# A change to a kernel

A Trainium2 kernel in Tile for eight cores. Each change is traced through the code before it is run; then its result is given, and at the end why.

## The inputs

From the reference program:

~~~python
D_MODEL = 1024
BATCH = 1
SEQ = 1024
DEPTH = 1
MEM_LEN = 256
D_MIX = D_MODEL
D_SGU = D_MIX // 2
SGU_HEADS = 4
SGU_HEAD_DIM = D_SGU // SGU_HEADS
CHUNK = 128
D_RWKV = D_MIX - D_SGU
RWKV_HEAD_DIM = 64
RWKV_HEADS = D_RWKV // RWKV_HEAD_DIM
DECAY_LORA = 64
ICL_LORA = 64
C_SGU = 3 * D_SGU
C_RWKV = 4 * D_RWKV + DECAY_LORA + ICL_LORA
C_IN = C_SGU + C_RWKV
XATTN_HEADS = 4
XATTN_HEAD_DIM = D_MODEL // XATTN_HEADS
RMS_EPS = 1e-6
LN_EPS = 1e-5
GN_EPS = 64e-5
kernel_name = 'hybrid_sgu_rwkv7_memxattn'
_first_inputs = setup_float32
~~~

The reference program's inputs, by name, type and shape, before any split over the cores:

~~~text
x: bfloat16 [1, 1024, 1024]
mem: bfloat16 [1, 256, 1024]
ln_mix_g: bfloat16 [1, 1024]
w_in: bfloat16 [1, 1024, 3712]
sgu_ln_g: bfloat16 [1, 512]
sgu_ln_b: bfloat16 [1, 512]
sgu_ws: bfloat16 [1, 4, 128, 128]
sgu_bs: bfloat16 [1, 4, 128]
sgu_out_g: bfloat16 [1, 512]
rw_mu: bfloat16 [1, 2176]
rw_w0: bfloat16 [1, 512]
rw_w2: bfloat16 [1, 64, 512]
rw_a0: bfloat16 [1, 512]
rw_a2: bfloat16 [1, 64, 512]
rw_k_k: bfloat16 [1, 512]
rw_k_a: bfloat16 [1, 512]
rw_r_k: bfloat16 [1, 8, 64]
rw_gn_g: bfloat16 [1, 512]
rw_gn_b: bfloat16 [1, 512]
w_out: bfloat16 [1, 1024, 1024]
ln_x_g: bfloat16 [1, 1024]
ln_mem_g: bfloat16 [1, 1024]
w_q: bfloat16 [1, 1024, 1024]
w_kv: bfloat16 [1, 1024, 2048]
w_o: bfloat16 [1, 1024, 1024]
ln_f_g: bfloat16 [1024]
~~~

## The kernel

This version passes the check below. Parts that the changes do not touch are left out, as marked.

~~~python
import ml_dtypes
import numpy as np
import concourse.bass as bass
import concourse.tile as tile
from concourse import mybir
from concourse.replica_groups import get_cc_xor_peer_info
F32 = mybir.dt.float32
BF = mybir.dt.bfloat16
AF = mybir.ActivationFunctionType
ALU = mybir.AluOpType
AX = mybir.AxisListType
GROUP = [list(range(8))]
LEVELS = [1, 2, 4, 8, 16, 32, 64]
E05 = float(np.exp(-0.5))
def input_shard_spec():
    return {}
def _consts():
    r = np.arange(128)
    ident = np.eye(128)
    blk = (r[:, None] // 64 == r[None, :] // 64).astype(np.float64)
    su = (r[:, None] < r[None, :]).astype(np.float64)
    iu = (r[:, None] <= r[None, :]).astype(np.float64)
# ... lines 23 to 34 left out
def kernel(tc, ins, outs, dbg=None):
# ... lines 36 to 40 left out
    V, S, G, PE = nc.vector, nc.scalar, nc.gpsimd, nc.tensor
    mm = PE.matmul
# ... lines 43 to 48 left out
    ):
        def ps(dt=F32, n=512):
            return psp.tile([128, n], dt, name="psbank", tag="psbank")
        def pb_(dt=F32, n=512):
            return psb.tile([128, n], dt, name="bgbank", tag="bgbank")
        def pm_(dt=F32, n=512):
            return psm.tile([128, n], dt, name="mdbank", tag="mdbank")
        def later(n):
            return tc.high_priority(offset=-n)
        MID, BG = 1500, 6000
        def T(shape, dt, name, tag=None):
            return sb.tile(shape, dt, name=name, tag=tag or name)
        def W(shape, dt, name, tag, bufs=2):
            return wk.tile(shape, dt, name=name, tag=tag, bufs=bufs)
        def bc(ap, n):
            return ap.unsqueeze(2).to_broadcast([ap.shape[0], ap.shape[1], n])
        f4 = lambda t: t[:].rearrange("p a t -> p (a t)")
        g4 = lambda t: t.rearrange("p h t -> p (h t)")
        nhalf = T([128, 8], F32, "nhalf")
        V.memset(nhalf[:], -0.5)
        ones = T([128, 128], F32, "ones")
        V.memset(ones[:], 1.0)
        warm = pm_()
        for i in range(8):
            mm(warm[:, 0:128], ones[:], ones[:], start=True, stop=True)
        def rsq(out, in_, eps, n=1, op=ALU.add):
            V.tensor_scalar(out, in_, eps, None, op0=op)
            G.tensor_tensor(out, out, nhalf[:, 0:n], op=ALU.pow)
        cb = T([128, cb_np.shape[1]], BF, "cb")
        pid = nc.sync.partition_id()
        xt = T([128, 1024], BF, "xt")
        nc.sync.dma_start(xt[:], ins["x"][0, bass.ds(pid * 128, 128), :])
        nc.sync.dma_start(cb[:, 0:128], cb_d[:, 0:128])
        xhT = T([128, 8], BF, "xhT")
        with nc.allow_non_contiguous_dma("halo row, transposed"):
            nc.sync.dma_start(xhT[:], ins["x"][0, bass.ds((pid * 128 + 1023) % 1024, 1), :].rearrange("o (k p) -> p (o k)", p=128))
        pm = T([128, 1], F32, "pm")
        nc.sync.dma_start(pm[:], pm_d[bass.ds(pid, 1), :, :].rearrange("o p f -> (o p) f"))
        identb = cb[:, 0:128]
        lmask = [cb[:, 128 * (1 + i):128 * (2 + i)] for i in range(7)]
        trilb = cb[:, 1024:1152]
        vcol = {}
        def vecs(name, items, engs):
            n_all = sum(n for _, _, n in items)
            vr = T([n_all, 128], BF, "vr" + name)
            row = 0
            for j, (nm, key, n) in enumerate(items):
                src = ins[key]
                if len(src.shape) == 3:
                    src = src.rearrange("o a b -> o (a b)")
                engs[j % len(engs)].dma_start(vr[row:row + n, :], src[0, :].rearrange("(a b) -> a b", b=128))
                vcol[nm] = (name, row, n)
                row += n
            return vr
        vra = vecs("a", [("mix", "ln_mix_g", 8), ("mu", "rw_mu", 17), ("w0", "rw_w0", 4), ("a0", "rw_a0", 4), ("kk", "rw_k_k", 4), ("ka", "rw_k_a", 4)],
                   [nc.scalar, nc.gpsimd])
        wv = ins["w_in"][0].rearrange("(k p) n -> p k n", p=128)
        wt = {}
        wt["lora"] = T([128, 8, 128], BF, "w_lora")[:]
        for nm in ("k", "v", "r", "sv", "su", "g"):
            wt[nm] = T([128, 8, 512], BF, "w_" + nm)[:]
        sgm = T([128, 6144], BF, "sgm", "KVr")
        wt["sg"] = sgm[:, 0:4096].rearrange("p (k n) -> p k n", k=8)
        mhi = sgm[:, 4096:6144].rearrange("p (k t) -> p k t", k=8)
        def loadw(nm, c0, n):
            nc.sync.dma_start(wt[nm], wv[:, :, c0:c0 + n])
        cf = T([128, cf_np.shape[1]], F32, "cf")
        nc.sync.dma_start(cf[:, 0:256], cf_d[:, 0:256])
        nc.sync.dma_start(wt["lora"], wv[:, :, 3584:3712])
        nc.sync.dma_start(wt["k"][:, :, 0:256], wv[:, :, 2048:2304])
        nc.sync.dma_start(wt["k"][:, :, 256:512], wv[:, :, 2304:2560])
        w2a2 = T([128, 512], BF, "w2a2", "vhi")
        nc.sync.dma_start(w2a2[0:64, :], ins["rw_w2"][0])
        nc.sync.dma_start(w2a2[64:128, :], ins["rw_a2"][0])
        nc.sync.dma_start(cf[:, 256:], cf_d[:, 256:])
        nc.sync.dma_start(cb[:, 128:], cb_d[:, 128:])
        identf, blk = cf[:, 0:128], cf[:, 128:256]
        mask2 = cf[:, 256:512]
        slf = cf[:, 512:640]
        selE, selO = cf[:, 640:704], cf[:, 704:768]
        i2 = cf[:, 768:832]
        loadw("r", 1536, 512)
        loadw("v", 2560, 512)
        vrb = vecs("b", [("rk", "rw_r_k", 4), ("gng", "rw_gn_g", 4), ("gnb", "rw_gn_b", 4), ("outg", "sgu_out_g", 4),
                         ("lnx", "ln_x_g", 8), ("lnm", "ln_mem_g", 8), ("bs", "sgu_bs", 4)], [nc.sync])
        memt = T([128, 2, 1024], BF, "memt")
        nc.sync.dma_start(memt[:], ins["mem"][0].rearrange("(m p) d -> p m d", p=128))
        loadw("sv", 512, 512)
        lngb = T([128, 2, 512], BF, "lngb")
        nc.sync.dma_start(lngb[:, 0], ins["sgu_ln_g"][0:1, :].to_broadcast([128, 512]))
        nc.sync.dma_start(lngb[:, 1], ins["sgu_ln_b"][0:1, :].to_broadcast([128, 512]))
        loadw("su", 0, 512)
        ws = T([128, 4, 128], BF, "ws")
        nc.sync.dma_start(ws[:], ins["sgu_ws"][0].rearrange("h t s -> t h s"))
        loadw("g", 3072, 512)
        loadw("sg", 1024, 512)
        vcs = {}
        def vcols(vr, name, pt):
            n = vr.shape[0]
            PE.transpose(pt[:, 0:n], vr[0:n, :], identb[0:n, 0:n])
            vcs[name] = T([128, n], F32, "vc" + name)
            V.tensor_copy(vcs[name][:], pt[:, 0:n])
        def col(nm, i=None):
            b, r0, n = vcol[nm]
            if i is None:
                return vcs[b][:, r0:r0 + n]
            return vcs[b][:, r0 + i:r0 + i + 1]
        thl = T([128, 2, 2, 128], BF, "thl", "vlo")
        c = T([128, 4, 130], F32, "c")
        xhi = T([128, 8, 130], BF, "xhi")
        xlo = T([128, 8, 130], BF, "xlo")
        ms = T([128, 3], F32, "ms")
        hs1 = T([128, 1], F32, "hs1")
        r2 = T([128, 2], F32, "r2")
        hg = T([128, 8], F32, "hg")
        scr = W([128, 1024], BF, "scr", "t512")
        hscr = T([128, 8], F32, "hscr")
        hr = T([128, 1], F32, "hr")
        rbx = T([128, 130], F32, "rbx")
        mu1 = T([128, 17], F32, "mu1")
        lo_t = T([128, 128], F32, "lo_t", "KV")
        ET = mybir.EngineType
        MN = T([128, 8, 128], F32, "MN")
        def shift(dest, p, m):
            z = W([128, 130], F32, "z", "z", bufs=3)
            V.tensor_tensor(z[:, 0:129], p, rbx[:, 0:129], op=ALU.mult)
            S.activation(dest, z[:, 1:129], AF.Copy, scale=mu1[:, m:m + 1])
            V.scalar_tensor_tensor(dest, z[:, 0:128], col("mu", m), dest, op0=ALU.mult, op1=ALU.add)
        with tc.manual_schedule(engines={ET.PE, ET.DVE, ET.Activation, ET.Pool}):
            G.memset(thl[:], 0.0)
            G.memset(c[:, :, 0:1], 0.0)
            for j in range(2):
                cs = slice(512 * j, 512 * j + 512)
                S.activation(scr[:, cs], xt[:, cs], AF.Square, scale=1.0 / 32.0, accum_out=ms[:, j:j + 1])
            px = [ps(BF, 1024), ps(BF, 1024)]
            for j in range(2):
                for k in range(4):
                    PE.transpose(px[j][:, k * 128:(k + 1) * 128], xt[:, (4 * j + k) * 128:(4 * j + k + 1) * 128], identb)
            V.scalar_tensor_tensor(hscr[:], xhT[:], 1.0 / 1024.0, xhT[:], op0=ALU.mult, op1=ALU.mult, accum_out=hs1[:])
            vcols(vra, "a", ps(BF, 1024))
            ph = ps()
            mm(ph[:, 0:1], ones[:], hs1[:], start=True, stop=True)
            warm = pm_()
            for i in range(6):
                mm(warm[:, 0:128], ones[:], ones[:], start=True, stop=True)
            V.tensor_scalar(r2[:, 0:1], ms[:, 0:1], ms[:, 1:2], 1e-6, op0=ALU.add, op1=ALU.add)
            V.tensor_scalar(r2[:, 1:2], ph[:, 0:1], 1e-6, None, op0=ALU.add)
            G.tensor_tensor(hg[:], xhT[:], col("mix"), op=ALU.mult)
            G.tensor_tensor(hg[:], hg[:], pm[:].to_broadcast([128, 8]), op=ALU.mult)
            G.tensor_copy(xhi[:, :, 0:1], hg[:].unsqueeze(2))
            G.tensor_tensor(xlo[:, :, 0:1], hg[:].unsqueeze(2), xhi[:, :, 0:1], op=ALU.subtract)
            G.tensor_tensor(r2[:], r2[:], nhalf[:, 0:2], op=ALU.pow)
            rstd = r2[:, 0:1]
            for k in range(8):
                pv = px[k // 4][:, k % 4 * 128:k % 4 * 128 + 128]
                S.activation(xhi[:, k, 1:129], pv, AF.Copy, scale=col("mix", k))
                V.scalar_tensor_tensor(xlo[:, k, 1:129], pv, col("mix", k), xhi[:, k, 1:129], op0=ALU.mult, op1=ALU.subtract)
            dgx = W([128, 128], F32, "dgx", "z", bufs=3)
            G.tensor_tensor(dgx[:], identf, rstd.to_broadcast([128, 128]), op=ALU.mult)
            G.tensor_copy(rbx[:, 0:1], r2[:, 1:2])
            G.tensor_scalar(hr[:], rstd, 0.5, None, op0=ALU.mult)
            p = ps()
            for k in range(8):
                mm(p[:, 0:129], wt["lora"][:, k, :], xhi[:, k, 0:129], start=(k == 0), stop=False)
            pr_ = ps()
            mm(pr_[:, 0:128], ones[:], dgx[:], start=True, stop=True)
            S.copy(rbx[:, 1:129], pr_[:, 0:128])
            for k in range(8):
                mm(p[:, 0:129], wt["lora"][:, k, :], xlo[:, k, 0:129], start=False, stop=(k == 7))
            V.tensor_scalar(mu1[:], col("mu"), -1.0, 1.0, op0=ALU.mult, op1=ALU.add)
            G.memset(MN[0:64, :, 64:128], 0.0)
            G.tensor_copy(MN[64:128, :, 0:64], identf[64:128, 64:128].unsqueeze(1).to_broadcast([64, 8, 64]))
            shift(lo_t[:], p[:, 0:129], 16)
        def zgroup(w, c0, n, mu0, dests, alloc):
            p = alloc()
            for a in range(n):
                o = p[:, a * 129:(a + 1) * 129]
                for k in range(8):
                    lw = wt[w][:, k, c0 + a * 128:c0 + (a + 1) * 128]
                    mm(o, lw, xhi[:, k, 0:129], start=(k == 0), stop=False)
                    mm(o, lw, xlo[:, k, 0:129], start=False, stop=(k == 7))
            for a in range(n):
                shift(dests[a], p[:, a * 129:a * 129 + 129], mu0 + a)
        kT = T([128, 4, 128], F32, "kT")
        rT = T([128, 4, 128], F32, "rT")
        vT = T([128, 4, 128], F32, "vT")
        gT = T([128, 4, 128], F32, "gT")
# ... lines 236 to 238 left out
        AR = T([128, 4, 2, 128], F32, "AR")
        Bt = T([128, 4, 128], F32, "Bt")
        Kt = T([128, 4, 128], F32, "Kt")
        Nb = T([128, 8, 128], BF, "Nb")
        hv = [slice(0, 2), slice(2, 4)]
        f2 = lambda t, g: t[:, 2 * g:2 * g + 2].rearrange("p a t -> p (a t)")
        ET = mybir.EngineType
        env = {}
        def a2a(dst, src):
            with tc.collective(replica_groups=GROUP, shared_outs=[dst], sems=1) as cc:
                inc = cc.remote_dma_broadcast_einops(dst, src, remote_sem=cc.sems[0], rearrange="R p S f -> S p R f")
                cc.wait_inc(cc.sems[0], inc, acquire=[dst])
        def allgather(dst, src):
            with tc.collective(replica_groups=GROUP, shared_outs=[dst], sems=1) as cc:
                inc = cc.remote_dma_broadcast_einops(dst, src, remote_sem=cc.sems[0], repeat="R p f -> S p R f")
                cc.wait_inc(cc.sems[0], inc, acquire=[dst])
        class Line:
            def __init__(self):
                self.todo, self.due = [], []
            def add(self, body, post=None, us=0.53):
                self.todo.append((body, post, us))
            def ready(self):
                return self.due or (self.todo and (self.todo[0][0] is not None or env.get("solved")))
            def run(self):
                if self.due:
                    self.due.pop(0)()
                if self.todo:
# ... lines 266 to 271 left out
                    if post is not None:
                        self.due.append(post)
                    return us
                return 0.0
            def flush(self):
                while self.todo or self.due:
                    self.run()
        mid, bg = Line(), Line()
        turn = [0]
        def alt(*a):
            turn[0] ^= 1
            return (pm_ if turn[0] else pb_)(*a)
        def need(key):
            while not env.get(key):
                bg.run()
        def fill(us):
            while us > 0.2 and (mid.ready() or bg.ready()):
                us -= (mid if mid.ready() else bg).run()
        def ksq(g):
            sq = W([128, 2, 128], F32, "sq", "t512")
            V.tensor_tensor(kkr[:, hv[g]], kT[:, hv[g]], bc(col("kk")[:, hv[g]], 128), op=ALU.mult)
            V.tensor_tensor(sq[:], kkr[:, hv[g]], kkr[:, hv[g]], op=ALU.mult)
            return sq
        def hsum(sq_, n, eps, op, alloc):
            p = alloc()
            for i in range(n):
                mm(p[:, 2 * i:2 * i + 2], sq_[:, i], blk[:, 0:128:64], start=True, stop=True)
            r8 = W([128, 2 * n], F32, "r8", "r8")
            rsq(r8[:], p[:, 0:2 * n], eps, 2 * n, op)
            rx = W([128, 2 * n, 64], F32, "rx", "t512")
            V.tensor_copy(rx[:], bc(r8[:], 64))
            return rx
        def hexp(rx, n, alloc):
            p = alloc()
            for i in range(n):
                PE.transpose(p[:, i * 128:(i + 1) * 128], rx[:, 2 * i:2 * i + 2, :].rearrange("p a d -> p (a d)"), identf)
            return p
        def ztile(line, w, a, mu0, dest, alloc, parts=2):
            n = 8 // parts
            def make(q):
                def body():
                    if q == 0:
                        env[w, a] = alloc()
                    p = env[w, a]
                    for k in range(n * q, n * q + n):
                        lw_ = wt[w][:, k, a * 128:(a + 1) * 128]
                        mm(p[:, 0:129], lw_, xhi[:, k, 0:129], start=(k == 0), stop=False)
                        mm(p[:, 0:129], lw_, xlo[:, k, 0:129], start=False, stop=(k == 7))
                return body
            def post():
                shift(dest[:, a], env[w, a][:, 0:129], mu0 + a)
            for q in range(parts):
                line.add(make(q), post if q == parts - 1 else None, 1.06 / parts)
        AT = T([128, 8, 4, 128], F32, "AT")
        R = T([128, 8, 128], F32, "R")
        Rb = T([128, 8, 128], BF, "Rb")
        k2 = T([128, 4, 128], F32, "k2")
        cen = T([128, 128], F32, "cen")
        with tc.manual_schedule(engines={ET.PE}):
            tanw = T([64, 128], F32, "tanw")
            S.activation(tanw[:], lo_t[0:64, :], AF.Tanh)
            S.copy(thl[64:128, 1, 0], lo_t[64:128, :])
            S.copy(thl[0:64, 0, 0], tanw[:])
            V.tensor_tensor(thl[64:128, 1, 1], lo_t[64:128, :], thl[64:128, 1, 0], op=ALU.subtract)
            V.tensor_tensor(thl[0:64, 0, 1], tanw[:], thl[0:64, 0, 0], op=ALU.subtract)
            zgroup("k", 0, 2, 4, [kT[:, 0], kT[:, 1]], ps)
            sq0 = ksq(0)
            hb = T([128, 8], F32, "hb")
            V.tensor_scalar_mul(hb[:, 0:4], col("w0"), 0.5)
            V.tensor_scalar_mul(hb[:, 4:8], col("a0"), 0.5)
            th = []
            for j in range(2):
                p = ps()
                for i in range(4):
                    o = p[:, i * 128:(i + 1) * 128]
                    mm(o, w2a2[:, i * 128:(i + 1) * 128], thl[:, j, 0], start=True, stop=False)
                    mm(o, w2a2[:, i * 128:(i + 1) * 128], thl[:, j, 1], start=False, stop=True)
                t = T([128, 4, 128], F32, "th%d" % j)
                for i in range(4):
                    S.activation(t[:, i], p[:, i * 128:(i + 1) * 128], AF.Tanh, scale=0.5, bias=hb[:, 4 * j + i:4 * j + i + 1])
                th.append(t)
            zgroup("k", 256, 2, 6, [kT[:, 2], kT[:, 3]], ps)
            sq1 = ksq(1)
            KE = 0.5 * E05
            cm = T([128, 4], F32, "cm")
            ncm = T([128, 4], F32, "ncm")
# ... lines 358 to 360 left out
            for g in range(2):
# ... lines 362 to 365 left out
                for i in (2 * g, 2 * g + 1):
                    S.activation(E2[:, i], c[:, i, 1:129], AF.Exp, scale=KE, bias=ncm[:, i:i + 1])
                    S.activation(E1[:, i, 0:129], c[:, i, 0:129], AF.Exp, scale=-KE, bias=cm[:, i:i + 1])
                V.tensor_scalar(f2(icn, g), f2(th[1], g), -0.5, -0.5, op0=ALU.mult, op1=ALU.add)
                G.tensor_tensor(icn[:, hv[g]], icn[:, hv[g]], E2[:, hv[g]], op=ALU.mult)
            for a in range(2):
                ztile(mid, "r", a, 0, rT, pb_)
            for a in range(4):
                ztile(mid, "v", a, 8, vT, pb_)
            fill(0.5)
            rx0 = hsum(sq0, 2, 1e-24, ALU.max, ps)
            fill(1.5)
            pk = [hexp(rx0, 2, ps), None]
            rx1 = hsum(sq1, 2, 1e-24, ALU.max, ps)
            fill(1.5)
            pk[1] = hexp(rx1, 2, ps)
            for g in range(2):
                V.scalar_tensor_tensor(f2(aT, g), f2(kkr, g), -1.0, pk[g][:, 0:256], op0=ALU.mult, op1=ALU.mult)
                V.tensor_tensor(AR[:, hv[g], 0, :], aT[:, hv[g]], E1[:, hv[g], 0:128], op=ALU.mult)
                V.tensor_tensor(Bt[:, hv[g]], aT[:, hv[g]], icn[:, hv[g]], op=ALU.mult)
            fill(0.5)
            for g in range(2):
                if g:
                    fill(1.0)
                pN = [ps(), ps()]
                for h in range(4 * g, 4 * g + 4):
                    i, hp = h // 2, slice(64 * (h % 2), 64 * (h % 2) + 64)
                    mm(pN[h % 2][:, (i % 2) * 128:(i % 2 + 1) * 128], AR[hp, i, 0], Bt[hp, i], start=True, stop=True)
                for e in range(2):
                    V.tensor_tensor(Nb[:, 4 * g + e:4 * g + e + 3:2], pN[e][:, 0:256].rearrange("p (i t) -> p i t", i=2),
                                    slf.unsqueeze(1).to_broadcast([128, 2, 128]), op=ALU.mult)
            D1 = T([128, 4], F32, "D1")
            S.activation(D1[:], c[:, :, 64], AF.Exp, scale=-KE)
            V.tensor_tensor(dlt[:], c[:, :, 128], c[:, :, 64], op=ALU.subtract)
            D2 = T([128, 4], F32, "D2")
            S.activation(D2[:], dlt[:], AF.Exp, scale=-KE)
            eL = T([128, 4], F32, "eL")
            S.activation(eL[:], c[:, :, 128], AF.Exp, scale=-KE)
            def nlevel(l):
                t = wk.tile([128, 8, 128], BF, name="Nl", tag="Nl", bufs=3)
                (V if l < 2 else G).tensor_tensor(t[:], Nb[:], lmask[l].unsqueeze(1).to_broadcast([128, 8, 128]), op=ALU.mult)
                return t
            def a_mats(q, half, j):
                def body():
                    pe = env["A", j, half] = [pm_(), pm_()]
                    for m in range(2):
                        for b, K_ in enumerate((Bt, Kt)):
                            for e in range(2):
                                i, hp = 2 * half + m, slice(64 * e, 64 * e + 64)
                                mm(pe[e][:, m * 256 + b * 128:m * 256 + b * 128 + 128], K_[hp, i], AR[hp, i, j], start=True, stop=True)
                def post():
                    for e in range(2):
                        hs = 4 * half + e
                        V.tensor_tensor(AT[:, hs:hs + 3:2, j:4:2, :], env["A", j, half][e][:].rearrange("p (m b t) -> p m b t", m=2, b=2),
                                        mask2[:, 128 * j:128 * j + 128].unsqueeze(1).unsqueeze(1).to_broadcast([128, 2, 2, 128]), op=ALU.mult)
                    env["A%d%d" % (half, j)] = True
                q.add(body, post, 1.1)
            def tr4(src, dst):
                def body():
                    p = env[src.name] = pm_()
                    for i in range(4):
                        PE.transpose(p[:, i * 128:(i + 1) * 128], src[:, i], identf)
                mid.add(body, lambda: S.copy(dst, env[src.name][:].rearrange("p (h d) -> p h d", h=8)))
            hka = T([128, 4], F32, "hka")
            hkb = T([128, 4], F32, "hkb")
            V.tensor_scalar_mul(hka[:], col("ka"), 0.5)
            V.tensor_scalar(hkb[:], col("ka"), -0.5, 1.0, op0=ALU.mult, op1=ALU.add)
            for i in range(4):
                S.activation(k2[:, i], th[1][:, i], AF.Identity, scale=hka[:, i:i + 1], bias=hkb[:, i:i + 1])
            st_dummy = T([128, 1], F32, "st_dummy")
            S.activation(st_dummy[:], k2[:, 3, 0:1], AF.Gelu)
            V.tensor_tensor(f4(k2), f4(k2), f4(kT), op=ALU.mult)
            G.tensor_tensor(Kt[:], k2[:], E2[:], op=ALU.mult)
            A1 = T([128, 4, 128], F32, "A1", "th1")
            G.tensor_tensor(A1[:], AR[:, :, 0, :], bc(D1[:], 128), op=ALU.mult)
            V.scalar_tensor_tensor(cen[:], blk, -1.0 / 64.0, identf, op0=ALU.mult, op1=ALU.add)
            Vt = T([128, 8, 64], F32, "Vt", "th0")
            Bk = T([128, 8, 64], F32, "Bk", "c")
            Kk = T([128, 8, 64], F32, "Kk", "kT")
            DL = T([128, 4, 64], F32, "DL")
            Bh = T([128, 4, 128], F32, "Bh", "G2")
            Kh = T([128, 4, 128], F32, "Kh", "kkr")
            G.tensor_tensor(Bh[:], Bt[:], bc(D2[:], 128), op=ALU.mult)
            G.tensor_tensor(Kh[:], Kt[:], bc(D2[:], 128), op=ALU.mult)
            def r_post():
                R1 = env["R1"] = T([128, 4, 128], F32, "R1", "th1")
                V.tensor_tensor(AR[:, :, 1, :], rT[:], E1[:, :, 1:129], op=ALU.mult)
                G.tensor_tensor(R1[:], AR[:, :, 1, :], bc(D1[:], 128), op=ALU.mult)
                V.tensor_tensor(rk[:], rT[:], k2[:], op=ALU.mult)
                G.tensor_tensor(rk[:], rk[:], bc(col("rk"), 128), op=ALU.mult)
            def vt(j):
                def body():
                    if j == 0:
                        env["vt"] = pm_()
                    for i in (2 * j, 2 * j + 1):
                        mm(env["vt"][:, i * 128:(i + 1) * 128], vT[:, i], cen[:], start=True, stop=True)
                mid.add(body, (lambda: S.copy(Vt[:], env["vt"][:].rearrange("p (h d) -> p h d", h=8))) if j else None)
            def r0():
                def body():
                    p = env["r0"] = pm_()
                    for h in range(8):
                        mm(p[:, h * 64:(h + 1) * 64], AT[:, h, 2], Vt[:, h], start=True, stop=True)
                def post():
                    pv = env["r0"][:].rearrange("p (h d) -> p h d", h=8)
                    S.copy(R[:, :, 64:128], pv)
                    V.tensor_copy(Rb[:, :, 64:128], pv)
                mid.add(body, post)
            tr4(A1, R[:, :, 0:64])
            vt(0)
            vt(1)
            ztile(mid, "r", 2, 0, rT, pb_)
            a_mats(mid, 0, 0)
            ztile(mid, "r", 3, 0, rT, pb_)
            a_mats(mid, 1, 0)
            tr4(Bh, Bk[:])
# ... lines 481 to 492 left out
            def vec_b():
                vcols(vrb, "b", pb_(BF, 1024))
            hgn = T([128, 12], F32, "hgn")
            def vec_b_post():
                V.tensor_scalar_mul(hgn[:, 0:4], col("gng"), 0.5)
                V.tensor_scalar_mul(hgn[:, 4:8], col("gnb"), 0.5)
                V.tensor_scalar_mul(hgn[:, 8:12], col("outg"), 0.5)
            bg.add(vec_b, vec_b_post, 0.1)
            def ws_tr():
                p = env["ws"] = pb_(BF, 1024)
                for h in range(4):
                    PE.transpose(p[:, h * 128:(h + 1) * 128], wsm[:, h], identb)
            def ztok(nm, post, alloc):
                def make(q):
                    def body():
                        if q == 0:
                            env[nm] = alloc()
                        p = env[nm]
                        mm(p[:], xhi[:, q, 1:129], wt[nm][:, q], start=(q == 0), stop=False)
                        mm(p[:], xlo[:, q, 1:129], wt[nm][:, q], start=False, stop=(q == 7))
                    return body
                for q in range(8):
                    bg.add(make(q), post if q == 7 else None)
            def sg_post():
                S.activation(tg[:], env["sg"][:], AF.Tanh, scale=hr[:])
                V.scalar_tensor_tensor(tg[:], tg[:], 1.0, env["sg"][:], op0=ALU.add, op1=ALU.mult)
            def sv_post():
                S.activation(vg[:], env["sv"][:], AF.Gelu, scale=rstd)
                st6 = T([128, 6], F32, "st6")
                mv = T([128, 2], F32, "mv")
                V.bn_stats(st6[:], vg[:])
                V.bn_aggr(mv[:], st6[:])
                rv = T([128, 1], F32, "rv")
                rsq(rv[:], mv[:, 1:2], 1e-5)
                V.scalar_tensor_tensor(vg[:], vg[:], mv[:, 0:1], lngb[:, 0], op0=ALU.subtract, op1=ALU.mult)
                V.scalar_tensor_tensor(vg[:], vg[:], rv[:], lngb[:, 1], op0=ALU.mult, op1=ALU.add)
                S.copy(vhi[:], vg[:])
                G.tensor_tensor(vlo[:], vg[:], vhi[:], op=ALU.subtract)
            def su_post():
                S.activation(ug[:], env["su"][:], AF.Gelu, scale=rstd)
            def sgu_mix():
                p = env["mix"] = pm_()
                for h in range(4):
                    o = p[:, h * 128:(h + 1) * 128]
                    mm(o, wsT[:, h], vhi[:, h * 128:(h + 1) * 128], start=True, stop=False)
                    mm(o, wsT[:, h], vlo[:, h * 128:(h + 1) * 128], start=False, stop=True)
            def sgu_mix_post():
                for h in range(4):
                    cs = slice(h * 128, (h + 1) * 128)
                    V.scalar_tensor_tensor(ug[:, cs], env["mix"][:, cs], col("bs", h), ug[:, cs], op0=ALU.add, op1=ALU.mult)
                mss = T([128, 1], F32, "mss")
                scr = W([128, 512], BF, "scr", "b512")
                S.activation(scr[:], ug[:], AF.Square, scale=float(512 ** -0.5), accum_out=mss[:])
                rss = T([128, 1], F32, "rss")
                rsq(rss[:], mss[:], 1e-6)
                G.tensor_tensor(rss[:], rss[:], rstd, op=ALU.mult)
                env["rss"] = rss
            def sgu_gate_post():
                sg_post()
                V.scalar_tensor_tensor(ug[:], ug[:], env["rss"][:], tg[:], op0=ALU.mult, op1=ALU.mult)
            def sgu_tr():
                p = env["ut"] = pm_()
                for i in range(4):
                    PE.transpose(p[:, i * 128:(i + 1) * 128], ug[:, i * 128:(i + 1) * 128], identf)
            def sgu_tr_post():
                tmp = W([128, 4, 128], F32, "stmp", "b512")
                V.tensor_tensor(tmp[:], env["ut"][:].rearrange("p (a t) -> p a t", a=4), bc(hgn[:, 8:12], 128), op=ALU.mult)
                S.copy(yhi[:, 0:4], tmp[:])
                V.tensor_tensor(ylo[:, 0:4], tmp[:], yhi[:, 0:4], op=ALU.subtract)
            rk = T([128, 4, 128], F32, "rk", "E2")
            G1 = T([128, 4, 128], F32, "G1", "bT")
            hS = T([128, 8, 128], F32, "hS", "AR")
            rbm = T([128, 256], F32, "rbm", "wsm")
            KV = T([128, 768], BF, "KV")
            rsm = T([128, 2], F32, "rsm")
            wkv = T([128, 2, 8, 128], BF, "wkv")
            for j in range(2):
                nc.sync.dma_start(wkv[:, j], ins["w_kv"][0, :, bass.ds(pid * 128 + 1024 * j, 128)].rearrange("(k p) n -> p k n", p=128))
            def halves(key, tags):
                return [T([128, 4, 1024], BF, key, tag) for tag in tags]
            def fetch(eng, t, key, j):
                eng.dma_start(t[j][:], ins[key][0].rearrange("(k p) n -> p k n", p=128)[:, 4 * j:4 * j + 4])
# ... lines 575 to 578 left out
            for j in range(2):
                fetch(nc.sync, w_out, "w_out", j)
            fetch(nc.sync, w_q, "w_q", 0)
            def mem_stats():
                msm = T([128, 2], F32, "msm")
                scr = W([128, 1024], BF, "scr", "b512")
                for m in range(2):
                    S.activation(scr[:], memt[:, m], AF.Square, scale=1.0 / 32.0, accum_out=msm[:, m:m + 1])
                rsq(rsm[:], msm[:], 1e-6, 2)
            def mem_prep():
                G.tensor_tensor(wsm[:], ws[:], trilb.unsqueeze(1).to_broadcast([128, 4, 128]), op=ALU.mult)
                for m in range(2):
                    V.tensor_scalar_mul(dg[:, m * 128:(m + 1) * 128], identf, rsm[:, m:m + 1])
            def mem_tr(j):
                def body():
                    p = env["mt", j] = pm_(BF, 1024)
                    for k in range(2):
                        for m in range(2):
                            PE.transpose(p[:, (2 * k + m) * 128:(2 * k + m + 1) * 128], memt[:, m, (2 * j + k) * 128:(2 * j + k + 1) * 128], identb)
                def post():
                    tmp = W([128, 2, 256], F32, "mtmp", "b512")
                    V.tensor_tensor(tmp[:], env["mt", j][:, 0:512].rearrange("p (k t) -> p k t", k=2), bc(col("lnm")[:, 2 * j:2 * j + 2], 256), op=ALU.mult)
                    S.copy(mhi[:, 2 * j:2 * j + 2], tmp[:])
                    G.tensor_tensor(mlo[j // 2][:, 2 * (j % 2):2 * (j % 2) + 2], tmp[:], mhi[:, 2 * j:2 * j + 2], op=ALU.subtract)
                bg.add(body, post)
            dg = W([128, 256], F32, "dg", "d", bufs=1)
            def mem_rb():
                def body():
                    p = env["rb"] = pm_()
                    mm(p[:, 0:256], ones[:], dg[:], start=True, stop=True)
                bg.add(body, lambda: S.copy(rbm[:], env["rb"][:, 0:256]))
            def mem_k(j):
                def body():
                    if j == 0:
                        env["mk"] = pm_()
                    p = env["mk"]
                    for k in (2 * j, 2 * j + 1):
                        mm(p[:, 0:256], wkv[:, 0, k], mhi[:, k], start=(k == 0), stop=False)
                        mm(p[:, 0:256], wkv[:, 0, k], mlo[k // 4][:, k % 4], start=False, stop=(k == 7))
                def post():
                    kf = W([128, 256], F32, "kf", "d", bufs=1)
                    V.tensor_tensor(kf[:], env["mk"][:, 0:256], rbm[:], op=ALU.mult)
                    V.tensor_copy(KV[:, 0:256], kf[:])
                    V.tensor_tensor(KV[:, 256:512], kf[:], KV[:, 0:256], op=ALU.subtract)
                bg.add(body, post if j == 3 else None)
            def mem_v(m):
                def body():
                    if m == 0:
                        env["mv"] = pm_()
                    p = env["mv"]
                    for k in range(8):
                        mm(p[:, m * 128:(m + 1) * 128], mhi[:, k, m * 128:(m + 1) * 128], wkv[:, 1, k], start=(m == 0 and k == 0), stop=(m == 1 and k == 7))
                def post():
                    for i in range(2):
                        S.activation(KV[:, 512 + i * 128:512 + (i + 1) * 128], env["mv"][:, i * 128:(i + 1) * 128], AF.Copy, scale=rsm[:, i:i + 1])
                bg.add(body, post if m else None)
            def bonus_post():
                env["G2"] = T([128, 4, 128], F32, "G2")
                V.scalar_tensor_tensor(f4(env["G2"]), env["b"][:], 0.5, f4(vT), op0=ALU.mult, op1=ALU.mult)
            def bonus(j):
                def body():
                    if j == 0:
                        env["b"] = pm_()
                    mm(env["b"][:, 256 * j:256 * j + 256], blk, f4(rk)[:, 256 * j:256 * j + 256], start=True, stop=True)
                bg.add(body, bonus_post if j else None)
            def gate_silu():
                gs = env["gs"] = W([128, 4, 128], F32, "gs", "b512")
                S.activation(gs[:], gT[:], AF.Tanh, scale=0.5)
                V.scalar_tensor_tensor(f4(gs), f4(gs), 1.0, f4(gT), op0=ALU.add, op1=ALU.mult)
                V.tensor_tensor(G1[:], gs[:], bc(hgn[:, 0:4], 128), op=ALU.mult)
                env["gated"] = True
            def gate_fold():
                G2, gs = env["G2"], env["gs"]
                G.tensor_tensor(G2[:], G2[:], bc(hgn[:, 4:8], 128), op=ALU.add)
                G.tensor_tensor(G2[:], G2[:], gs[:], op=ALU.mult)
                env["folded"] = True
            def res_tr(dt):
                def body():
                    p = env["x", dt] = pm_(BF, 1024)
                    for k in range(4):
                        PE.transpose(p[:, k * 128:(k + 1) * 128], xt[:, (4 * dt + k) * 128:(4 * dt + k + 1) * 128], identb)
                bg.add(body, lambda: S.copy(g4(hS[:, 4 * dt:4 * dt + 4]), env["x", dt][:, 0:512]), 0.3)
            def proj(p, w, hi, lo, dt, ks, first, last):
                for k in ks:
                    for a in range(4):
                        o = p[:, a * 128:(a + 1) * 128]
                        lw_ = w[k // 4][:, k % 4, (4 * dt + a) * 128:(4 * dt + a + 1) * 128]
                        mm(o, lw_, hi[:, k], start=(k == first and a == 0), stop=False)
                        mm(o, lw_, lo[:, k], start=False, stop=(k == last and a == 3))
            def kv_gather():
                allgather(KVr[:], KV[:])
            mem_stats()
            for j in range(4):
                mem_tr(j)
            bg.add(lambda: None, mem_prep, 0.0)
            ztok("sv", sv_post, pb_)
            bg.add(None, None, 0.0)
            ztile(bg, "g", 0, 12, gT, pb_)
            a_mats(bg, 0, 1)
            ztile(bg, "g", 1, 12, gT, pb_)
            a_mats(bg, 1, 1)
            for a in range(2, 4):
                ztile(bg, "g", a, 12, gT, pb_)
            for j in range(2):
                bonus(j)
            bg.add(lambda: None, gate_silu, 0.0)
            bg.add(ws_tr, lambda: S.copy(g4(wsT[:]), env["ws"][:, 0:512]), 0.3)
            mem_rb()
            for j in range(4):
                mem_k(j)
            bg.add(lambda: env.update(mk_done=True), None, 0.0)
            ztok("su", su_post, pb_)
            bg.add(sgu_mix, sgu_mix_post, 0.6)
            ztok("sg", sgu_gate_post, pb_)
            for m in range(2):
                mem_v(m)
            bg.add(lambda: None, kv_gather, 0.0)
            for dt in range(2):
                res_tr(dt)
            Nl = [nlevel(0)]
            fill(2.0)
            T0 = [None, None]
            TT0 = [None, None]
            for g in range(2):
                hs = slice(4 * g, 4 * g + 4)
                t = W([128, 4, 128], BF, "Tm", "Tm%d" % g)
                V.tensor_tensor(t[:], Nl[0][:, hs], identb.unsqueeze(1).to_broadcast([128, 4, 128]), op=ALU.add)
                p = ps(BF, 1024)
                for h in range(4):
# ... lines 708 to 712 left out
            TF = T([128, 8, 128], BF, "TF", "X")
            TTF = T([128, 8, 128], BF, "TTF")
# ... lines 715 to 786 left out
            X = T([128, 8, 128], F32, "X")
# ... lines 788 to 820 left out
        EV = T([128, 8, 128], F32, "EV")
        SA = T([128, 8, 64], F32, "SA", "Rb")
# ... lines 823 to 856 left out
            def yout(h):
                hp = slice(64 * (h % 2), 64 * (h % 2) + 64)
                return hp, pY[h % 2][hp, (h // 2) * 128:(h // 2 + 1) * 128]
# ... lines 860 to 960 left out
            def p_tr(j):
                p = ps(BF, 1024)
                for a in range(2):
                    for m in range(2):
                        PE.transpose(p[:, (2 * a + m) * 128:(2 * a + m + 1) * 128], pb[:, 2 * j + a, m * 128:(m + 1) * 128], identb)
                pT[j] = W([128, 4, 128], BF, "pT", "pT")
                V.tensor_copy(g4(pT[j][:]), p[:, 0:512])
            def attend(j):
                p = ps()
                for a in range(4):
                    e = 4 * j + a
                    for m in range(2):
                        mm(p[:, a * 128:(a + 1) * 128], KVr[:, e, 512 + m * 128:512 + (m + 1) * 128], pT[j][:, 2 * (a // 2) + m], start=(m == 0), stop=(m == 1))
                S.copy(g4(oT[:, 4 * j:4 * j + 4]), p[:])
            def w_o_part(es, i):
                p, c0, n = ph[i]
                for e in es:
                    mm(p[:, 0:n], oT[:, e], w_o[e // 4][:, e % 4, c0:c0 + n], start=False, stop=(e == 7))
# ... lines 979 to 1032 left out
~~~

## The check

Each version is built for the chip and then run in the instruction-level simulator with its race detector on. The run must end, and the outputs must be finite and agree with the reference within bounds. A version can fail by a data race, a semaphore race, a deadlock, NaN or inf, wrong values, a read of memory that it has not written, or a refusal by the build. The simulator fills memory that was never written with NaN and refuses most reads of bytes that still belong to an earlier tile. Tile gives a tile its slot at its first write; tiles of one tag take their slots in the order in which the code first writes them, while other ready work may be reordered; a deadlock over slots is found when the kernel is built.

## Change 1, to the kernel above

~~~diff
--- before.py
+++ after.py
@@ -87,10 +87,14 @@
         identb = cb[:, 0:128]
         lmask = [cb[:, 128 * (1 + i):128 * (2 + i)] for i in range(7)]
         trilb = cb[:, 1024:1152]
-        vcol = {}
+        vcol, vn = {}, {}
         def vecs(name, items, engs):
             n_all = sum(n for _, _, n in items)
-            vr = T([n_all, 128], BF, "vr" + name)
+            vr = T([128, 128], BF, "vr" + name)
+            if name == "a":
+                V.memset(vr[32:64, :], 0.0)
+                V.memset(vr[64:128, :], 0.0)
+            vn[name] = n_all
             row = 0
             for j, (nm, key, n) in enumerate(items):
                 src = ins[key]
@@ -127,7 +131,8 @@
         slf = cf[:, 512:640]
         selE, selO = cf[:, 640:704], cf[:, 704:768]
         i2 = cf[:, 768:832]
-        loadw("r", 1536, 512)
+        for j in range(2):
+            nc.sync.dma_start(wt["r"][:, :, 256 * j:256 * j + 256], wv[:, :, 1536 + 256 * j:1792 + 256 * j])
         loadw("v", 2560, 512)
         vrb = vecs("b", [("rk", "rw_r_k", 4), ("gng", "rw_gn_g", 4), ("gnb", "rw_gn_b", 4), ("outg", "sgu_out_g", 4),
                          ("lnx", "ln_x_g", 8), ("lnm", "ln_mem_g", 8), ("bs", "sgu_bs", 4)], [nc.sync])
@@ -144,7 +149,7 @@
         loadw("sg", 1024, 512)
         vcs = {}
         def vcols(vr, name, pt):
-            n = vr.shape[0]
+            n = vn[name]
             PE.transpose(pt[:, 0:n], vr[0:n, :], identb[0:n, 0:n])
             vcs[name] = T([128, n], F32, "vc" + name)
             V.tensor_copy(vcs[name][:], pt[:, 0:n])
@@ -163,6 +168,7 @@
         hg = T([128, 8], F32, "hg")
         scr = W([128, 1024], BF, "scr", "t512")
         hscr = T([128, 8], F32, "hscr")
+        xs = T([128, 8, 128], F32, "xs", "AR")
         hr = T([128, 1], F32, "hr")
         rbx = T([128, 130], F32, "rbx")
         mu1 = T([128, 17], F32, "mu1")
@@ -181,28 +187,35 @@
                 cs = slice(512 * j, 512 * j + 512)
                 S.activation(scr[:, cs], xt[:, cs], AF.Square, scale=1.0 / 32.0, accum_out=ms[:, j:j + 1])
             px = [ps(BF, 1024), ps(BF, 1024)]
-            for j in range(2):
+            def x_tr(j):
                 for k in range(4):
                     PE.transpose(px[j][:, k * 128:(k + 1) * 128], xt[:, (4 * j + k) * 128:(4 * j + k + 1) * 128], identb)
+            def x_scale(j):
+                xk = slice(4 * j, 4 * j + 4)
+                V.tensor_tensor(xs[:, xk], px[j][:, 0:512].rearrange("p (k t) -> p k t", k=4), bc(col("mix")[:, xk], 128), op=ALU.mult)
+                S.copy(xhi[:, xk, 1:129], xs[:, xk])
+            x_tr(0)
             V.scalar_tensor_tensor(hscr[:], xhT[:], 1.0 / 1024.0, xhT[:], op0=ALU.mult, op1=ALU.mult, accum_out=hs1[:])
             vcols(vra, "a", ps(BF, 1024))
+            x_tr(1)
             ph = ps()
             mm(ph[:, 0:1], ones[:], hs1[:], start=True, stop=True)
             warm = pm_()
             for i in range(6):
                 mm(warm[:, 0:128], ones[:], ones[:], start=True, stop=True)
+            x_scale(0)
             V.tensor_scalar(r2[:, 0:1], ms[:, 0:1], ms[:, 1:2], 1e-6, op0=ALU.add, op1=ALU.add)
             V.tensor_scalar(r2[:, 1:2], ph[:, 0:1], 1e-6, None, op0=ALU.add)
+            x_scale(1)
             G.tensor_tensor(hg[:], xhT[:], col("mix"), op=ALU.mult)
             G.tensor_tensor(hg[:], hg[:], pm[:].to_broadcast([128, 8]), op=ALU.mult)
             G.tensor_copy(xhi[:, :, 0:1], hg[:].unsqueeze(2))
             G.tensor_tensor(xlo[:, :, 0:1], hg[:].unsqueeze(2), xhi[:, :, 0:1], op=ALU.subtract)
             G.tensor_tensor(r2[:], r2[:], nhalf[:, 0:2], op=ALU.pow)
             rstd = r2[:, 0:1]
-            for k in range(8):
-                pv = px[k // 4][:, k % 4 * 128:k % 4 * 128 + 128]
-                S.activation(xhi[:, k, 1:129], pv, AF.Copy, scale=col("mix", k))
-                V.scalar_tensor_tensor(xlo[:, k, 1:129], pv, col("mix", k), xhi[:, k, 1:129], op0=ALU.mult, op1=ALU.subtract)
+            for j in range(2):
+                xk = slice(4 * j, 4 * j + 4)
+                V.tensor_tensor(xlo[:, xk, 1:129], xs[:, xk], xhi[:, xk, 1:129], op=ALU.subtract)
             dgx = W([128, 128], F32, "dgx", "z", bufs=3)
             G.tensor_tensor(dgx[:], identf, rstd.to_broadcast([128, 128]), op=ALU.mult)
             G.tensor_copy(rbx[:, 0:1], r2[:, 1:2])
@@ -219,6 +232,12 @@
             G.memset(MN[0:64, :, 64:128], 0.0)
             G.tensor_copy(MN[64:128, :, 0:64], identf[64:128, 64:128].unsqueeze(1).to_broadcast([64, 8, 64]))
             shift(lo_t[:], p[:, 0:129], 16)
+            cen = T([128, 128], F32, "cen")
+            hka = T([128, 4], F32, "hka")
+            hkb = T([128, 4], F32, "hkb")
+            V.tensor_scalar_mul(hka[:], col("ka"), 0.5)
+            V.tensor_scalar(hkb[:], col("ka"), -0.5, 1.0, op0=ALU.mult, op1=ALU.add)
+            V.scalar_tensor_tensor(cen[:], blk, -1.0 / 64.0, identf, op0=ALU.mult, op1=ALU.add)
         def zgroup(w, c0, n, mu0, dests, alloc):
             p = alloc()
             for a in range(n):
@@ -298,13 +317,11 @@
                 mm(p[:, 2 * i:2 * i + 2], sq_[:, i], blk[:, 0:128:64], start=True, stop=True)
             r8 = W([128, 2 * n], F32, "r8", "r8")
             rsq(r8[:], p[:, 0:2 * n], eps, 2 * n, op)
-            rx = W([128, 2 * n, 64], F32, "rx", "t512")
-            V.tensor_copy(rx[:], bc(r8[:], 64))
-            return rx
+            return r8
         def hexp(rx, n, alloc):
             p = alloc()
             for i in range(n):
-                PE.transpose(p[:, i * 128:(i + 1) * 128], rx[:, 2 * i:2 * i + 2, :].rearrange("p a d -> p (a d)"), identf)
+                mm(p[:, i * 128:(i + 1) * 128], bc(rx[:, 2 * i:2 * i + 2], 64), identf, start=True, stop=True)
             return p
         def ztile(line, w, a, mu0, dest, alloc, parts=2):
             n = 8 // parts
@@ -326,7 +343,6 @@
         R = T([128, 8, 128], F32, "R")
         Rb = T([128, 8, 128], BF, "Rb")
         k2 = T([128, 4, 128], F32, "k2")
-        cen = T([128, 128], F32, "cen")
         with tc.manual_schedule(engines={ET.PE}):
             tanw = T([64, 128], F32, "tanw")
             S.activation(tanw[:], lo_t[0:64, :], AF.Tanh)
@@ -336,19 +352,17 @@
             V.tensor_tensor(thl[0:64, 0, 1], tanw[:], thl[0:64, 0, 0], op=ALU.subtract)
             zgroup("k", 0, 2, 4, [kT[:, 0], kT[:, 1]], ps)
             sq0 = ksq(0)
-            hb = T([128, 8], F32, "hb")
-            V.tensor_scalar_mul(hb[:, 0:4], col("w0"), 0.5)
-            V.tensor_scalar_mul(hb[:, 4:8], col("a0"), 0.5)
             th = []
             for j in range(2):
                 p = ps()
                 for i in range(4):
                     o = p[:, i * 128:(i + 1) * 128]
-                    mm(o, w2a2[:, i * 128:(i + 1) * 128], thl[:, j, 0], start=True, stop=False)
+                    r_a = vcol["a0" if j else "w0"][1] + i
+                    mm(o, vra[:], identb[:, r_a:r_a + 1].to_broadcast([128, 128]), start=True, stop=False)
+                    mm(o, w2a2[:, i * 128:(i + 1) * 128], thl[:, j, 0], start=False, stop=False)
                     mm(o, w2a2[:, i * 128:(i + 1) * 128], thl[:, j, 1], start=False, stop=True)
                 t = T([128, 4, 128], F32, "th%d" % j)
-                for i in range(4):
-                    S.activation(t[:, i], p[:, i * 128:(i + 1) * 128], AF.Tanh, scale=0.5, bias=hb[:, 4 * j + i:4 * j + i + 1])
+                S.activation(f4(t), p[:], AF.Tanh, scale=0.5)
                 th.append(t)
             zgroup("k", 256, 2, 6, [kT[:, 2], kT[:, 3]], ps)
             sq1 = ksq(1)
@@ -372,9 +386,8 @@
                 ztile(mid, "r", a, 0, rT, pb_)
             for a in range(4):
                 ztile(mid, "v", a, 8, vT, pb_)
-            fill(0.5)
             rx0 = hsum(sq0, 2, 1e-24, ALU.max, ps)
-            fill(1.5)
+            fill(2.0)
             pk = [hexp(rx0, 2, ps), None]
             rx1 = hsum(sq1, 2, 1e-24, ALU.max, ps)
             fill(1.5)
@@ -392,8 +405,7 @@
                     i, hp = h // 2, slice(64 * (h % 2), 64 * (h % 2) + 64)
                     mm(pN[h % 2][:, (i % 2) * 128:(i % 2 + 1) * 128], AR[hp, i, 0], Bt[hp, i], start=True, stop=True)
                 for e in range(2):
-                    V.tensor_tensor(Nb[:, 4 * g + e:4 * g + e + 3:2], pN[e][:, 0:256].rearrange("p (i t) -> p i t", i=2),
-                                    slf.unsqueeze(1).to_broadcast([128, 2, 128]), op=ALU.mult)
+                    S.copy(Nb[:, 4 * g + e:4 * g + e + 3:2], pN[e][:, 0:256].rearrange("p (i t) -> p i t", i=2))
             D1 = T([128, 4], F32, "D1")
             S.activation(D1[:], c[:, :, 64], AF.Exp, scale=-KE)
             V.tensor_tensor(dlt[:], c[:, :, 128], c[:, :, 64], op=ALU.subtract)
@@ -426,10 +438,6 @@
                     for i in range(4):
                         PE.transpose(p[:, i * 128:(i + 1) * 128], src[:, i], identf)
                 mid.add(body, lambda: S.copy(dst, env[src.name][:].rearrange("p (h d) -> p h d", h=8)))
-            hka = T([128, 4], F32, "hka")
-            hkb = T([128, 4], F32, "hkb")
-            V.tensor_scalar_mul(hka[:], col("ka"), 0.5)
-            V.tensor_scalar(hkb[:], col("ka"), -0.5, 1.0, op0=ALU.mult, op1=ALU.add)
             for i in range(4):
                 S.activation(k2[:, i], th[1][:, i], AF.Identity, scale=hka[:, i:i + 1], bias=hkb[:, i:i + 1])
             st_dummy = T([128, 1], F32, "st_dummy")
@@ -438,7 +446,6 @@
             G.tensor_tensor(Kt[:], k2[:], E2[:], op=ALU.mult)
             A1 = T([128, 4, 128], F32, "A1", "th1")
             G.tensor_tensor(A1[:], AR[:, :, 0, :], bc(D1[:], 128), op=ALU.mult)
-            V.scalar_tensor_tensor(cen[:], blk, -1.0 / 64.0, identf, op0=ALU.mult, op1=ALU.add)
             Vt = T([128, 8, 64], F32, "Vt", "th0")
             Bk = T([128, 8, 64], F32, "Bk", "c")
             Kk = T([128, 8, 64], F32, "Kk", "kT")
~~~

### Trace

**Step 1. Hunks in order.**
- `vecs`: `vr` grows from `[n_all, 128]` to `[128, 128]`; for "a", two memsets on rows 32:64 and 64:128; `vn[name]` keeps the row count.
- `wt["r"]`: one load becomes two.
- `vcols`: `n = vn[name]`.
- New `xs`, F32 `[128, 8, 128]`, tag "AR".
- `x_tr`/`x_scale`: the order of `px[1]` and the `vcols` bank changes; `xhi` and `xlo` come from `xs`.
- `cen`, `hka`, `hkb` move into the first manual block.
- `hsum` returns `r8`; `hexp` becomes a matmul with a broadcast stationary operand.
- `hb` is dropped; a matmul from `vra` adds w0/a0; one Tanh covers four slices.
- `fill(0.5)` and `fill(1.5)` merge into `fill(2.0)`.
- `Nb` is copied by ScalarE without `slf`.

**Step 2. Who writes every row of `vra`?** Counts are 8+17+4+4+4+4 = 41, so DMAs write rows 0..40. The memsets `vr[32:64, :]` and `vr[64:128, :]` write rows 32..127. The union is 0..127. Rows 32..40 are written twice, memset first in code and DMA after. The overlap is on one tile, so dependency tracking orders it. Row 32 holds the last a0 row (29..32) and its DMA crosses the memset boundary, still after it. For "b" the count is 4+4+4+4+8+8+4 = 36, and only `vr[0:n, :]` is read. The unwritten rows 36..127 are read by no printed line. A partition of `vr` still costs 256 bytes, so space is unchanged.

**Step 3. The r load.** j=0: destination 0:256, source 1536:1792. j=1: 256:512, source 1792:2048. The union is the old 1536:2048.

**Step 4. Do the x transposes and the banks jam?** TensorE order is now: four transposes to `px[0]`, the `vcols` transpose, four to `px[1]`, `ph`, six warm matmuls. VectorE order is `hscr`/`hs1`, the `vcs` copy, `x_scale(0)`, two `r2` operations, `x_scale(1)`. `ph` waits for `hs1`, first in VectorE's list, which needs no TensorE result. The depth of "psbank" is left out. The old code held px[0], px[1] and the `vcols` bank together, so it is at least three. With three, the new order fills px[0], pt, px[1]; `ph` needs pt back, and its release is the `vcs` copy, which needs only the already issued transpose. Then `p` needs a slot: `x_scale(0)` frees px[0], because `xlo` now reads `xs`, not PSUM. `pr_` can take px[1]'s slot after `x_scale(1)`. No cycle.

**Step 5. Values and operands of `x_scale`.** `px[j][:, 0:512]` as (4,128) times `bc(col("mix")[:, xk], 128)`: one PSUM input and one SBUF input, inside the Trainium skill's PSUM page rule of at most one PSUM tensor input. The bf16 read is aligned. Output `xs[:, xk]` is `[128,4,128]`. For j=1, xk=4:8 and mix columns 4..7, matching transposes of chunks 4..7. `S.copy` rounds to `xhi[:, xk, 1:129]`, and `xlo = xs - xhi` over the same range. This is the old pair of values. Column 0 is still written by GpSimd from `hg`. ScalarE reads `xs` in SBUF, and VectorE's PSUM bank is not the one TensorE writes next. The subtraction reads `xhi` written by ScalarE, a tracked dependency.

**Step 6. Does `xs` collide with `AR`?** `xs` takes 8·128·4 = 4096 bytes, and `AR` takes 4·2·128·4 = 4096. Write order on the tag is xs, AR, hS. The last printed read of `xs` is the `xlo` subtraction in the first block. `AR` is first written after `pk`, whose inputs depend on `xlo` through `zgroup`. The release precedes the need.

**Step 7. Moved constants.** `cen` reads `blk` and `identf`, both in `cf[:, 0:256]`, loaded before the block. `hka`/`hkb` read `col("ka")` from `vcs["a"]`, written earlier on VectorE. Their later uses keep the same Python names. They follow `shift` on VectorE and hold nothing that TensorE needs to finish that shift.

**Step 8. The bias matmul.** out[m,t] = Σ_k vra[k,m]·ident[k,r_a] = vra[r_a,m]. Rows: mix 0..7, mu 8..24, w0 25..28, a0 29..32. `vcol[...][1]` is the row, so j=0,i=0 gives 25 and j=1,i=3 gives 32. All 128 rows are contracted, and step 2 shows each is finite. The three matmuls have start, none, stop; each slice's group closes before the next slice's start clears the bank's bits, and no earlier slice accumulates again. The activation gives tanh(0.5(z+w0)), which equals the old scale 0.5 with bias 0.5·w0. Output is 512 columns, one bank.

**Step 9. `hexp`.** `r8` is `[128, 4]`; `bc(rx[:, 2i:2i+2], 64)` is `[128,2,64]`, 128 stationary columns, F32 with F32 `identf`. out[m,t] = r8[t, 2i + m//64], the same as transposing the expanded tile. Is the shape legal? The partition comes from dim 0 and later dims are element steps, with zero a valid step; the SBUF page of the Trainium skill gives operands 4-D step/count pairs. It does not say whether the builder takes a 3-D stationary operand with step 0. The element count fits; this remains a small open risk.

**Step 10. Lifetime of `r8`.** It now lives until `hexp`. rx0 is consumed by `hexp` before the second `hsum` is written in code. Two buffers suffice. The old `rx` used a two-buffer tag too, so any left-out caller could hold at most two before `hexp`. Left-out callers passing `rx` elsewhere cannot be checked.

**Step 11. Fill counts.** Old: 0.5 runs one 0.53 body; 1.5 runs three (1.5, 0.97, 0.44). New: 2.0, 1.47, 0.94, 0.41 runs four. The total before `hexp` is four either way, so bank requests from `mid` keep their order. The `sq0` wait falls on TensorE without filler, which costs time only.

**Step 12. Is `slf` needed?** `Nb` now holds upper-triangle products. The printed reader is `nlevel`: `Nb[:] * lmask[l]`. If each `lmask` lies inside the strict lower triangle, the product is unchanged. The lines of `_consts` that build it are left out, as are later readers of `Nb`. Can the upper part be inf, so that a zero mask gives NaN? The exponents are centred with `cm`/`ncm`; the span over 128 steps is at most about 0.607·128 ≈ 78, below fp32's e^88, and bf16 has the same range. Finite entries times zero give zero. The seven masks match `LEVELS` of a block triangular inverse, which makes one-sided masks natural, but no printed line proves it. ScalarE reads PSUM legally and writes bf16 to SBUF; both `e` slices of each `g` are written, covering heads 0..7.

**Step 13. Weighing.** No printed line shows a fault. The riskiest new access is the full-height read `vra[:]`, closed by the two memsets plus DMA rows 0..40. Remaining doubts, in order: one-sidedness of `lmask` (wrong values), then the broadcast stationary operand (build refusal). The forecast is that the version passes.

Verdict before the run: it passes the check (chance of passing: 77 in 100).

### Result

The version was refused by the build.

~~~text
AssertionError: matmul: the stationary operand (lhsT) lowers to [[4, 128], [1, 2], [0, 64]], which must be a [K, M] pattern with exactly one free dimension (got 3 dims including the partition dim); slice or rearrange lhsT so its free dims merge (the compiler back end: "RHS AP can only have one free dimension")
~~~

## Trying a fix

Step 9 left this risk open. [4, 128] is `r8`'s pitch and partitions; [1, 2], [0, 64] are the free dims of `bc(rx[:, 2 * i:2 * i + 2], 64)`, which cannot merge. Each head needs its own broadcast column, stationary for 64 output partitions; this spares the expanded copy.

~~~diff
--- before.py
+++ after.py
@@ -322,5 +322,6 @@
             p = alloc()
             for i in range(n):
-                mm(p[:, i * 128:(i + 1) * 128], bc(rx[:, 2 * i:2 * i + 2], 64), identf, start=True, stop=True)
+                for e in range(2):
+                    mm(p[64 * e:64 * e + 64, i * 128:(i + 1) * 128], rx[:, 2 * i + e:2 * i + e + 1].to_broadcast([128, 64]), identf, start=True, stop=True)
             return p
         def ztile(line, w, a, mu0, dest, alloc, parts=2):
~~~

Each stationary operand becomes [4, 128], [0, 64], one free dimension, and the two outputs fill partitions 0 to 63 and 64 to 127 with the same values. Their starts clear different quadrants, and no group remains open. New risk: a zero step in the stationary operand may be refused. The build stopped here, so a two-sided `lmask` or a left-out caller expecting the expanded `rx` could still show. Passing is more likely than not. Chance of passing: 77 in 100.

The patched version passed the check.

The run confirms that the build takes a stationary operand with one zero-step free dimension, and that the whole change then passes; the patched version was not run on a chip. The patch cures the fault. It gives up the single matmul per `i` for two with 64 output partitions each, and still does without the expanded `rx` copy. The doubt about a left-out caller was a guess, and the check shows no fault there.

## Why change 1 failed

The rule comes from the message: the free dims of `lhsT` must fold into one. Two dims with counts above 1 fold only if the outer step equals the inner step times its count, and here 1 is not 0 · 64 = 0.

Before the change, `V.tensor_copy` wrote the expanded `rx`, and `rearrange("p a d -> p (a d)")` folded its steps 64 and 1 into one run of 128.

On a chip. The build refuses this version, so no program exists and nothing reaches a chip.

The trace in hindsight. Step 9 reached the exact line and asked the right question, then left it as "a small open risk". It relied on the general 4-D step/count layout of operands and on the legality of step 0, and counted 128 columns. It did not test whether `[128,2,64]` folds into one free dimension. The replaced line pointed there too: it flattened its view with `"p a d -> p (a d)"`, and printed matmuls such as those on `vra[:]` and `ones[:]` pass stationary operands with one free dimension.

Step 13's "No printed line shows a fault" is false, since the new `mm` line in `hexp` shows it. Step 13 then ranked this doubt below the one about `lmask` and named `vra[:]` the riskiest access, a read that step 2 had already covered. The `lmask` doubt was no fault in this check: the patched version keeps the `S.copy` into `Nb` without `slf`, and it passes.

To carry over. When a change feeds a view with more than one free dim, a broadcast one included, straight to a matmul as `lhsT`, write out its step/count pairs and check that the free dims fold into one. A step-0 dim inside a dim of nonzero step does not fold when both counts are above 1.
